# Transformer layer with chunked recurrence, latent attention and feed-forward block

A Trainium2 kernel in Tile, and a series of changes to it. Each change is traced through the code, then its result is given.

The input and each weight piece are split into a rounded high part and a remainder, and `in_tile` multiplies them on the Tensor engine into a PSUM accumulator of one bank. The halves of that accumulator are joined, scaled by the broadcast norm `rsB`, and for the recurrent branch mixed with the previous token by `shifted`. Keys, decays and values then feed a recurrence over four chunks of 64 tokens, while the latent branch builds queries and keys for eight causal softmax heads, and a feed-forward block closes the layer. Tiles of one tag share a fixed number of slots, for example 21 for `s4`, 5 for `t1` and 3 for `mm`. Dependencies recorded in the order of the code set waits between engines, and the list `pend` delays some work until the `flush()` at the end of a later `in_tile`.

## The inputs

The reference program's inputs, by name, type and shape:

~~~text
x: float32 [1, 256, 2048]
positions: int32 [1, 256]
attn_norm_g: float32 [1, 2048]
w_in: float32 [1, 2048, 4448]
rwkv_mu: float32 [1, 3360]
rwkv_w0: float32 [1, 1024]
rwkv_w2: float32 [1, 64, 1024]
rwkv_a0: float32 [1, 1024]
rwkv_a2: float32 [1, 64, 1024]
rwkv_g2: float32 [1, 160, 1024]
rwkv_k_k: float32 [1, 1024]
rwkv_k_a: float32 [1, 1024]
rwkv_r_k: float32 [1, 16, 64]
rwkv_gn_w: float32 [1, 1024]
rwkv_gn_b: float32 [1, 1024]
mla_q_norm_g: float32 [1, 512]
mla_w_uq: float32 [1, 512, 1536]
mla_kv_norm_g: float32 [1, 512]
mla_w_ukv: float32 [1, 512, 2048]
w_out: float32 [1, 2048, 2048]
ffn_norm_g: float32 [1, 2048]
ffn_w_gate: float32 [1, 2048, 5632]
ffn_w_up: float32 [1, 2048, 5632]
ffn_conv_w: float32 [1, 3, 5632]
ffn_conv_b: float32 [1, 5632]
ffn_w_down: float32 [1, 5632, 2048]
final_norm_g: float32 [2048]
~~~

## The kernel

This version passes the check below. Parts that the changes do not touch are left out, as marked.

~~~python
import math
from contextlib import ExitStack
import numpy as np
import concourse.bass as bass
import concourse.tile as tile
from concourse import mybir
from concourse._compat import with_exitstack
F32 = mybir.dt.float32
F32R = mybir.dt.float32r
BF16 = mybir.dt.bfloat16
I32 = mybir.dt.int32
AF = mybir.ActivationFunctionType
ALU = mybir.AluOpType
AX = mybir.AxisListType
P = 128
T = 256
DM = 2048
KT = DM // P
F = 5632
NFT = F // P
NIN = 35
EPS = 1e-6
GN_EPS = 64e-5
EXPH = math.exp(-0.5)
SC = 192.0 ** -0.5
MAGIC = 12582912.0
VOFF = {}
# ... lines 28 to 32 left out
NVEC = _o
C_ID, C_MK, C_CAUS, C_BLK, C_INVF, C_SGN, NCST = 0, 128, 256, 384, 386, 387, 388
def _two_pi_parts():
    from fractions import Fraction
    tp = Fraction(314159265358979323846264338327950288419716939937510, 10 ** 50) * 2
    out = []
    for lsb in (9, 21, 33):
        c = Fraction(int(tp * 2 ** lsb), 2 ** lsb)
        out.append(float(c))
        tp -= c
    c3r = Fraction(out[2]) + tp
    return out[0], out[1], out[2], float(c3r), float(tp)
@with_exitstack
def hybrid_layer(ctx: ExitStack, tc: tile.TileContext, a: dict, out: bass.AP):
    nc = tc.nc
    V, S, PE = nc.vector, nc.scalar, nc.tensor
    PSUM = bass.MemoryType.PSUM
    sb = ctx.enter_context(tc.tile_pool(name="sb", bufs=1))
    ps = ctx.enter_context(tc.tile_pool(name="ps", bufs=1, space=PSUM))
    dr = ctx.enter_context(tc.tile_pool(name="dr", bufs=1, space=bass.MemoryType.DRAM))
    uid = [0]
    def nm(s):
        uid[0] += 1
        return f"{s}{uid[0]}"
    NT2, NAT, NS4, NRAW, NHI, NLO, NMM, NCH, NT1 = 3, 2, 21, 3, 3, 3, 3, 3, 5
    def s4(dt=F32, n="s4"):
        return sb.tile([P, 1024], dt, tag="s4", name=nm(n), bufs=NS4)
    def sv(n):
        return sb.tile([P, 1024], F32, tag="sv", name=nm(n), bufs=3)
    def a8(n, dt=F32R):
        return sb.tile([P, 8, T], dt, tag="a8", name=nm(n), bufs=4)
    def hl4(n):
        return a8(n).rearrange("p (k s) t -> p k s t", s=2)
    def t1(n, w=T, dt=F32):
        return sb.tile([P, 260], dt, tag="t1", name=nm(n), bufs=NT1)[:, :w]
    def t2(n, w=T, dt=F32):
        return sb.tile([P, 384], dt, tag="t2", name=nm(n), bufs=NT2)[:, :w]
    def st(n, w):
        return sb.tile([P, 32], F32, tag="st", name=nm(n), bufs=8)[:, :w]
    def mm(n="mm"):
        return ps.tile([P, 512], F32, tag="mm", name=nm(n), bufs=NMM)
    def ch(n="ch"):
        return ps.tile([P, 512], F32, tag="ch", name=nm(n), bufs=NCH)
    def at(n="at"):
        return ps.tile([P, 512], F32, tag="at", name=nm(n), bufs=NAT)
    def con(shape, n, dt=F32):
        return sb.tile(shape, dt, name=n, bufs=1)
    pad = con([P, 8], "pad")
    nc.gpsimd.memset(pad, 0.0)
    xT = a["xT"]
    xs_ = [hl4("x") for _ in range(4)]
    pad2 = con([P, 8], "pad2")
    nc.gpsimd.memset(pad2, 0.0)
    vec = con([P, NVEC], "vec")
    cst = con([P, NCST], "cst")
    def vv(name, i, rows=slice(0, P)):
        return vec[rows, VOFF[name] + i:VOFF[name] + i + 1]
    ident = cst[:, C_ID:C_ID + P]
    gmask = cst[:, C_MK:C_MK + P]
    blk2 = cst[:, C_BLK:C_BLK + 2]
    nc.scalar.dma_start(vec, a["vec"])
    def piece(src, dst=None, eng=None):
        raw = sb.tile([P, 1024], F32, tag="raw", name=nm("raw"), bufs=NRAW)
        last_w[0] = nc.sync.dma_start(raw, src).ins
        if dst is None:
            hi = sb.tile([P, 1024], F32R, tag="hi", name=nm("hi"), bufs=NHI)
            lo = sb.tile([P, 1024], F32R, tag="lo", name=nm("lo"), bufs=NLO)
        else:
            hi, lo = (dst.rearrange("p k t -> p (k t)")[:, q * 1024:(q + 1) * 1024] for q in range(2))
        S.copy(hi, raw)
        sub = (eng or V).tensor_tensor(lo, raw, hi.bitcast(F32), ALU.subtract).ins
        if eng is None:
            last_lo[0] = sub
        return hi, lo
    def xsplit(g):
        raw = s4(n="xraw").rearrange("p (k t) -> p k t", k=4)
        nc.sync.dma_start(raw, xT[:, g * 4:(g + 1) * 4, :])
        for j in range(4):
            k = g * 4 + j
            h = xs_[g][:, j, 0, :]
            S.activation(h, raw[:, j, :], AF.Copy, scale=vv("ag", k))
            last_x[0] = V.scalar_tensor_tensor(xs_[g][:, j, 1, :], raw[:, j, :], vv("ag", k),
                                               h.bitcast(F32), ALU.mult, ALU.subtract).ins
        return raw
    last_w, last_lo, last_x = [None], [None], [None]
    pend = []
    def flush(every=False):
        now = [f for n, f in pend if n == 0 or every]
        pend[:] = [(n - 1, f) for n, f in pend if n > 0 and not every]
        for f in now:
            f()
    def prod_b(acc, pieces, act, kt0, n, first, last):
        hi, lo = pieces
        for j in range(n):
            PE.matmul(acc, hi[:, j * P:(j + 1) * P], act(kt0 + j), start=first and j == 0, stop=False,
                      skip_group_check=True)
        for j in range(n):
            PE.matmul(acc[:, :T], lo[:, j * P:(j + 1) * P], act(kt0 + j)[:, 0, :], start=False,
                      stop=last and j == n - 1, skip_group_check=True)
    def joined(dst, acc, scale, rows=slice(0, P)):
        S.copy(dst, acc[rows, T:])
        V.tensor_tensor(dst, acc[rows, :T], dst, ALU.add)
        V.tensor_tensor(dst, dst, scale[rows], ALU.mult)
    def prod_a(accs, pieces, act_hi, act_lo, kt0, n, first, last, tbs=(0, 1)):
        hi, lo = pieces
        for j in range(n):
            wh, wl = hi[:, j * 512:(j + 1) * 512], lo[:, j * 512:(j + 1) * 512]
            for tb in tbs:
                ah = act_hi(kt0 + j)[:, tb * P:(tb + 1) * P]
                al = act_lo(kt0 + j)[:, tb * P:(tb + 1) * P]
                PE.matmul(accs[tb], ah, wh, start=first and j == 0, stop=False)
                PE.matmul(accs[tb], ah, wl, start=False, stop=False)
                PE.matmul(accs[tb], al, wh, start=False, stop=last and j == n - 1)
    x_hl = lambda k: xs_[k // 4][:, k % 4, :, :]
    def in_tile(i, pf=mm):
        acc = pf()
        for h in range(2):
            eng = nc.gpsimd if h and 17 <= i < 25 else None
            prod_b(acc, piece(a["win"][i, h], eng=eng), x_hl, h * 8, 8, h == 0, h == 1)
        flush()
        return acc
    def rsqrt(src, scale, eps, w, eng=None, part=None):
        e = eng or nc.gpsimd
        m, y, t = st("rm", w), st("ry", w), st("rt", w)
        if part is None:
            e.tensor_scalar(m, src, 0.5 * scale, 0.5 * eps, ALU.mult, ALU.add)
        else:
            e.tensor_scalar(part, part, 0.5 * scale, 0.5 * eps, ALU.mult, ALU.add)
            e.tensor_scalar(m, src, 0.5 * scale, part, ALU.mult, ALU.add)
        e.tensor_scalar(y.bitcast(I32), m.bitcast(I32), -0.5, float(0x5f3759df - 2 ** 22 - 2 ** 31), ALU.mult, ALU.add)
        for _ in range(3):
            if e is V and w == 1:
                V.scalar_tensor_tensor(t, y, m, y, ALU.mult, ALU.mult)
            else:
                e.tensor_tensor(t, y, y, ALU.mult)
                e.tensor_tensor(t, t, m, ALU.mult)
            if e is V:
                V.scalar_tensor_tensor(y, t, -1.5, y, ALU.add, ALU.mult)
            else:
                e.tensor_scalar(t, t, -1.5, None, ALU.add)
                e.tensor_tensor(y, y, t, ALU.mult)
        return y
    def bcast(rs, dst, pf=ch, tf=t1):
        pb = pf("rsb")
        for tb in range(2):
            dg = tf("dg", P)
            V.tensor_scalar(dg, ident, rs[:, tb:tb + 1], None, ALU.mult)
            PE.matmul(pb[:, tb * P:(tb + 1) * P], ones, dg, start=True, stop=True)
        return V.tensor_copy(dst, pb[:, :T]).ins
    def sq_acc(pss, sq, first, last):
        for tb in range(2):
            PE.matmul(pss[tb][:, 0:2], sq[:, tb * P:(tb + 1) * P], ones[:, 0:2], start=first, stop=last)
    def sq_rs(pss, n):
        m = st("ssm", 2)
        for tb in range(2):
            V.tensor_copy(m[:, tb:tb + 1], pss[tb][:, 0:1])
        return rsqrt(m, 1.0 / n, EPS, 2)
    cosR = con([P, T], "cosR")
    sinR = con([P, T], "sinR")
    def rope_tables():
        rp = [t2("rp", 384) for _ in range(3)]
        wide = s4(n="rw")
        posi = s4(n="rposi")[:, 0:T]
        nc.gpsimd.dma_start(posi.bitcast(I32), a["pos"].broadcast_to([P, T]))
        c1, c2, c3, c3r, c4r = _two_pi_parts()
        tpi = 2.0 * math.pi
        ang, k0, kh, lo = (wide[:, i * T:(i + 1) * T] for i in range(4))
        w, sn, cn = (u[:, :T] for u in rp)
        with tc.issue_after(last_x[0]):
            V.tensor_copy(ang, posi.bitcast(I32))
        V.tensor_scalar(ang, ang, cst[:, C_INVF:C_INVF + 1], None, ALU.mult)
        def rnd(dst, src, scale):
            V.tensor_scalar(dst, src, scale, MAGIC, ALU.mult, ALU.add)
            V.tensor_scalar(dst, dst, MAGIC, None, ALU.subtract)
        def fms(k, c, x=ang, o=ang):
            V.scalar_tensor_tensor(o, k, -c, x, ALU.mult, ALU.add)
        e24, e12 = 2.0 ** 24, 2.0 ** 12
        rnd(k0, ang, 1.0 / (tpi * e24))
        fms(k0, c1 * e24)
        fms(k0, c2 * e24)
        rnd(kh, ang, 1.0 / (tpi * e12))
        fms(kh, c1 * e12)
        fms(kh, c2 * e12)
        fms(k0, c3 * e24)
        V.tensor_scalar(lo, kh, c3r * e12, None, ALU.mult)
        V.scalar_tensor_tensor(lo, k0, c4r * e24, lo, ALU.mult, ALU.add)
        V.tensor_tensor(w, ang, lo, ALU.subtract)
        rnd(w, w, 1.0 / tpi)
        fms(w, c1)
        fms(w, c2)
        V.tensor_tensor(ang, ang, lo, ALU.subtract)
        fms(w, c3r)
        V.tensor_scalar(ang, ang, 3.1415925, -3.1415925, ALU.min, ALU.max)
        S.activation(sinR, ang, AF.Sin, scale=cst[:, C_SGN:C_SGN + 1])
        S.activation(cn, ang, AF.Sin, scale=0.5)
        S.activation(cn, cn, AF.Square)
        V.tensor_scalar(cosR, cn, -2.0, 1.0, ALU.mult, ALU.add)
    def sigmoid_(t, rows=slice(0, P)):
        S.activation(t[rows], t[rows], AF.Tanh, scale=0.5)
        V.tensor_scalar(t[rows], t[rows], 0.5, 0.5, ALU.mult, ALU.add)
    ones = con([P, P], "ones")
    nc.gpsimd.memset(ones, 1.0)
    wps = at("wps")
    for _ in range(20):
        PE.matmul(wps[:, :P], ones, ones, start=True, stop=True)
    hb = [con([P, 260], f"hb{i}") for i in range(2)]
    for u in hb:
        nc.gpsimd.memset(u[:, 0:2], 0.0)
    hbn = [0]
    def hbuf():
        hbn[0] += 1
        return hb[hbn[0] % 2][:, 0:258]
    early = s4(n="early")
    cmask = early[:, 3 * T:4 * T]
    nc.gpsimd.memset(cmask, 1.0)
    nc.gpsimd.memset(cmask.rearrange("p (c t) -> p c t", t=64)[:, :, 0:1], 0.0)
    warm = st("warm", 2)
    S.activation(warm, ones[:, 0:2], AF.Sin)
    acc0 = [mm(), mm(), at()]
    pcs = {}
    wt0 = (0, 25, 26)
    ssx = st("ssx", 4)
    kacc = {}
    def sums(h):
        for tb in range(2):
            t, o = s4(n="xt"), h * 2 + tb
            nc.sync.dma_start(t, a["x"][tb * P:(tb + 1) * P, h * 1024:(h + 1) * 1024])
            S.activation(t, t, AF.Square, accum_out=ssx[:, o:o + 1])
    with tc.manual_schedule(engines={mybir.EngineType.SP}):
        for g in range(4):
            xsplit(g)
            if g == 0:
                nc.scalar.dma_start(cst, a["cst"])
            if g % 2 == 0:
                for i in range(2):
                    pcs[i, g // 2] = piece(a["win"][wt0[i], g // 2])
            for i in range(2):
                hl = tuple(u[:, (g % 2) * 512:(g % 2 + 1) * 512] for u in pcs[i, g // 2])
                prod_b(acc0[i], hl, x_hl, g * 4, 4, g == 0, g == 3)
        for h in range(2):
            prod_b(acc0[2], piece(a["win"][26, h]), x_hl, h * 8, 8, h == 0, h == 1)
        sums(0)
        kacc[0] = in_tile(1)
        dve0 = last_lo[0]
        sums(1)
        kacc[1] = in_tile(2, ch)
        rsB = sb.tile([P, T], F32, tag="rsB", name="rsB", bufs=1)
        V.tensor_tensor(ssx[:, 0:2], ssx[:, 0:2], ssx[:, 2:4], ALU.add)
        bcast(rsqrt(ssx[:, 0:2], 1.0 / DM, EPS, 2, V), rsB)
        kacc[2] = in_tile(3, ch)
        rope_tables()
        lora = s4(n="lora")
        nc.sync.dma_start(lora, a["lora"])
    om_mu = con([P, 27], "om_mu")
    nkk = con([P, 8], "nkk")
    hkk = con([P, 8], "hkk")
    hka = con([P, 8], "hka")
    om_ka = con([P, 8], "om_ka")
    hw0 = con([P, 16], "hw0")
    brk = con([P, 8, 2], "brk")
    with tc.issue_after(dve0):
        V.tensor_scalar(om_mu, vec[:, VOFF["mu"]:VOFF["mu"] + 27], -1.0, 1.0, ALU.mult, ALU.add)
        V.tensor_scalar(nkk, vec[:, VOFF["kk"]:VOFF["kk"] + 8], -1.0, None, ALU.mult)
        V.tensor_scalar(hkk, vec[:, VOFF["kk"]:VOFF["kk"] + 8], 0.5, None, ALU.mult)
        V.tensor_scalar(hka, vec[:, VOFF["ka"]:VOFF["ka"] + 8], 0.5, None, ALU.mult)
        V.tensor_scalar(om_ka, vec[:, VOFF["ka"]:VOFF["ka"] + 8], -0.5, 1.0, ALU.mult, ALU.add)
        V.tensor_scalar(hw0, vec[:, VOFF["w0"]:VOFF["w0"] + 16], 0.5, None, ALU.mult)
        V.tensor_tensor(brk, vec[:, VOFF["rk"]:VOFF["rk"] + 8].unsqueeze(2).broadcast_to([P, 8, 2]),
                        blk2.unsqueeze(1).broadcast_to([P, 8, 2]), ALU.mult)
    cmb = con([P, 3 * P], "cmb", BF16)
    nc.gpsimd.memset(cmb[:, P:2 * P], 0.0)
    idb = con([P, P], "idb", BF16)
    with tc.issue_after(dve0):
        for b in (0, 2):
            V.tensor_copy(cmb[:, b * P:(b + 1) * P], cst[:, C_CAUS:C_CAUS + P])
        V.tensor_copy(idb, ident)
    def shifted(acc, i, rows=slice(0, P), dst=None):
        h = hbuf()[:, 1:258]
        joined(h[rows, 1:257], acc, rsB, rows)
        o = t1("sh") if dst is None else dst
        S.activation(o[rows], h[rows, 1:257], AF.Copy, scale=om_mu[rows, i:i + 1])
        V.scalar_tensor_tensor(o[rows], h[rows, 0:256], vv("mu", i, rows), o[rows], ALU.mult, ALU.add)
        return o
    sg1 = con([P, T], "sg1")
    sg2 = con([P, T], "sg2")
    kpe = [con([P, T], f"kpe{h}") for h in range(2)]
    for h in range(2):
        nc.gpsimd.memset(kpe[h], 0.0)
    wa = shifted(acc0[0], 0, dst=early[:, 2 * T:3 * T])
    S.activation(wa[0:64], wa[0:64], AF.Tanh)
    shifted(acc0[1], 25, dst=sg1)
    sigmoid_(sg1)
    AR = [s4(n="AR").rearrange("p (g c s t) -> p g c s t", g=2, c=4, s=2) for _ in range(4)]
    BK = [s4(n="BK").rearrange("p (g c s t) -> p g c s t", g=2, c=4, s=2) for _ in range(4)]
    PC = con([P, 8, 4], "PC")
    def kv_(pp, g):
        return BK[pp][:, g, :, 0, :]
    def bv_(pp, g):
        return BK[pp][:, g, :, 1, :]
    def decay(pp):
        tw, ta, pi = (s4(n=u)[:, 0:2 * T] for u in ("tw", "ta", "pi"))
        pw, pa = ch("lw"), ch("la")
        for g in range(2):
            p = pp * 2 + g
            cs = slice(g * T, (g + 1) * T)
            for rows, dst in ((slice(0, 64), pw), (slice(64, 128), pa)):
                PE.matmul(dst[:, cs], lora[rows, p * P:(p + 1) * P], wa[rows], start=g == 0, stop=True,
                          skip_group_check=True)
        for g in range(2):
            p = pp * 2 + g
            cs = slice(g * T, (g + 1) * T)
            S.activation(tw[:, cs], pw[:, cs], AF.Tanh, bias=hw0[:, p:p + 1], scale=0.5)
            S.activation(ta[:, cs], pa[:, cs], AF.Tanh, bias=hw0[:, 8 + p:9 + p], scale=0.5)
        S.activation(tw, tw, AF.Copy, bias=0.5, scale=0.5)
        for g in range(2):
            cs = slice(g * T, (g + 1) * T)
            V.tensor_tensor_scan(tw[:, cs], cmask, tw[:, cs], 0.0, ALU.mult, ALU.add)
        S.activation(pi, tw, AF.Exp, scale=EXPH)
        S.activation(AR[pp][:, :, :, 1, :], tw.rearrange("p (g c t) -> p g c t", g=2, t=64), AF.Exp, scale=-EXPH)
        for g in range(2):
            p = pp * 2 + g
            cs = slice(g * T, (g + 1) * T)
            ta4, pi4 = (u[:, cs].rearrange("p (c t) -> p c t", c=4) for u in (ta, pi))
            V.scalar_tensor_tensor(bv_(pp, g), ta4, 1.0, pi4, ALU.add, ALU.mult)
            S.activation(ta[:, cs], ta[:, cs], AF.Identity, bias=om_ka[:, p:p + 1], scale=hka[:, p:p + 1])
            V.tensor_tensor(kv_(pp, g), ta4, pi4, ALU.mult)
        V.tensor_copy(PC[:, pp * 2:pp * 2 + 2, :], AR[pp][:, :, :, 1, 63])
    acc = acc0[2]
    kraw, ksw = early[:, 0:T], early[:, T:2 * T]
    joined(kraw[0:64], acc, rsB, slice(0, 64))
    shifted(acc, 26, rows=slice(64, 96), dst=sg2)
    sigmoid_(sg2, slice(64, 96))
    nc.gpsimd.dma_start(kraw[64:128], kraw[0:64])
    for j in range(4):
        nc.gpsimd.dma_start(ksw[j * 32:(j + 1) * 32], kraw[(j ^ 1) * 32 % 64:(j ^ 1) * 32 % 64 + 32])
    V.tensor_tensor(kraw, kraw, cosR, ALU.mult)
    V.tensor_tensor(ksw, ksw, sinR, ALU.mult)
    for h in range(2):
        hs = slice(h * 64, h * 64 + 64)
        V.tensor_tensor(kpe[h][hs], kraw[hs], ksw[hs], ALU.add)
    DP = (0, 0, 2, 4)
    ssP = ch("ssP")
    for p in range(8):
        pp, g = p // 2, p % 2
        for q in range(4):
            if DP[q] == p:
                decay(q)
        acc = kacc[p] if p in kacc else in_tile(1 + p)
        k = shifted(acc, 1 + p)
        kc = k.rearrange("p (c t) -> p c t", t=64)
        sq = t1("ksq")
        S.activation(sq, k, AF.Square, scale=vv("kk", p))
        def key_ss(p=p, sq=sq):
            for w in range(2):
                PE.matmul(ssP[:, w * 16 + p * 2:w * 16 + p * 2 + 2], sq[:, w * P:(w + 1) * P], blk2,
                          start=True, stop=True)
        pend.append((0, key_ss))
        V.scalar_tensor_tensor(AR[pp][:, g, :, 0, 1:64], kc[:, :, 1:64], nkk[:, p:p + 1],
                               AR[pp][:, g, :, 1, 0:63], ALU.mult, ALU.mult)
# ... lines 392 to 396 left out
    def key_norms():
        mt0 = st("mt0", 32)
        for h in range(2):
            for r in range(2):
                V.tensor_scalar(mt0[h * 64:h * 64 + 64].rearrange("p (w r q) -> p w r q", w=2, r=2)[:, :, r, :],
                                ssP[r * 64:r * 64 + 64, 0:32].rearrange("p (w q h) -> p w q h", w=2, h=2)[:, :, :, h],
                                1e-24, None, ALU.max)
        V.reciprocal(mtok, mt0)
    def key_norms_p():
        pmt = ch("pmt")
        PE.transpose(pmt[0:32, 0:P], mtok, ident)
        for pb in range(4):
            V.tensor_copy(Mp[pb * 32:(pb + 1) * 32, :], pmt[0:32, pb * 32:(pb + 1) * 32])
    pend.append((0, key_norms))
    BKt = []
    G1 = [[] for _ in range(4)]
    dL = dr.tile([P, 32, 32], F32, name="dL")
# ... lines 414 to 416 left out
    for p in range(8):
# ... lines 418 to 426 left out
        def bonus(p=p, pr=pr):
            for w in range(2):
                PE.matmul(boP[:, w * 16 + p * 2:w * 16 + p * 2 + 2], pr[:, w * P:(w + 1) * P], brk[:, p, :],
                          start=True, stop=True)
        def gram(p=p, pp=pp):
# ... lines 432 to 458 left out
            for c in range(3):
# ... lines 460 to 465 left out
                S.copy(BKt[c][:, pp * 2:pp * 2 + 2, :], pt[:, 0:T].rearrange("p (a t) -> p a t", a=2))
        pend.append((0, bonus))
        if g == 1:
            pend.append((0, gram))
    def bonus_rows():
        for r in range(2):
            V.tensor_copy(bon[:, r * 32:r * 32 + 32], boP[r * 64:r * 64 + 64, 0:32])
    pend.append((0, bonus_rows))
    TT = con([P, 32, 64], "TT")
    T11 = []
    Lps = []
    def solve_load():
        Lps.append(sv("Lp").rearrange("p (i t) -> p i t", i=32))
        nc.sync.dma_start(Lps[0], dL)
    def solve():
        Lp = Lps[0]
        Tq = sv("Tq").rearrange("p (s t) -> p s t", s=32)
        tm = t1("tm")
        nc.gpsimd.memset(Tq, 0.0)
        nc.gpsimd.memset(Tq.rearrange("p s t -> p (s t)")[:, 0:1024:33], 1.0)
        nc.gpsimd.memset(TT, 0.0)
        V.tensor_tensor(Lp, Lp, Mp.unsqueeze(1).broadcast_to([P, 32, 32]), ALU.mult)
        for i in range(31):
# ... lines 489 to 493 left out
        dT = dr.tile([P, 32, 32], F32, name="dT")
# ... lines 495 to 497 left out
        dU = dr.tile([2, 32, 32, 32], F32, name="dU")
        for h in range(2):
            T11.append(sv("T11").rearrange("p (q s) -> p q s", q=32))
        for h in range(2):
            nc.sync.dma_start(dU[h], tp[h * 64:h * 64 + 32])
        for h in range(2):
            nc.sync.dma_start(T11[h][64:96], dU[h].rearrange("q s t -> s q t"))
        for h in range(2):
            for b in range(2):
                k0 = h * 64 + b * 32
                nc.sync.dma_start(TT[k0:k0 + 32, :, b * 32:(b + 1) * 32], dT[k0:k0 + 32].rearrange("q s t -> s q t"))
    pend.append((0, solve_load))
    pend.append((1, solve))
    UV = [s4(n="UV").rearrange("p (e t) -> p e t", e=8) for _ in range(4)]
    for c in range(4):
        nc.gpsimd.memset(UV[c][64:128], 0.0)
    for pp in range(4):
        vt = []
        for g in range(2):
            vt.append(shifted(in_tile(17 + pp * 2 + g), 17 + pp * 2 + g))
        pt = ch("pv")
        for g in range(2):
            for w in range(2):
                PE.transpose(pt[:, (g * 2 + w) * P:(g * 2 + w + 1) * P], vt[g][:, w * P:(w + 1) * P], ident)
        ptv = pt.rearrange("p (g w t) -> p g w t", g=2, w=2)
        for w in range(2):
            for r in range(2):
                S.copy(UV[w * 2 + r][0:64, pp * 2:pp * 2 + 2, :], ptv[r * 64:r * 64 + 64, :, w, :])
    RT = sv("RT").rearrange("p (q s) -> p q s", q=32)
    for qh in range(2):
        pr_ = ch("pR")
        for q in range(16):
            qq = qh * 16 + q
            for h in range(2):
                o0 = h * 64 + 32
                PE.matmul(pr_[o0:o0 + 32, q * 32:(q + 1) * 32], G1[qq // 8][qq % 8 // 4][64:96, h * 4 + qq % 4, 32:64],
                          T11[h][64:96, qq, :], start=True, stop=True, tile_position=(64, o0))
        for h in range(2):
            o0 = h * 64 + 32
            V.tensor_tensor(RT[o0:o0 + 32, qh * 16:(qh + 1) * 16, :],
                            pr_[o0:o0 + 32].rearrange("p (q s) -> p q s", q=16),
                            mtok[o0:o0 + 32, qh * 16:(qh + 1) * 16].unsqueeze(2).broadcast_to([32, 16, 32]), ALU.mult)
    for qh in range(2):
        pr_ = ch("pT")
        for h in range(2):
            r0, o0 = h * 64 + 32, h * 64
            for q in range(16):
                qq = qh * 16 + q
                PE.matmul(pr_[o0:o0 + 32, q * 32:(q + 1) * 32], RT[r0:r0 + 32, qq, :],
                          TT[r0:r0 + 32, qq, 32:64], start=True, stop=True, tile_position=(r0, o0))
        for h in range(2):
            o0 = h * 64
# ... lines 550 to 552 left out
    ST = [con([P, 4, P], f"ST{hf}") for hf in range(2)]
    for hf in range(2):
        nc.gpsimd.memset(ST[hf], 0.0)
    XB = [sb.tile([P, 512], F32, tag="xs", name=nm("XB"), bufs=2).rearrange("p (a t) -> p a t", a=4) for _ in range(2)]
    for hf in range(2):
        nc.gpsimd.memset(XB[hf], 0.0)
    HS = (slice(0, 64), slice(64, 128))
    ylast = [None] * 4
    def chunk(c):
        w, r = c // 2, c % 2
        rs_ = HS[r]
        for hf in range(2):
            px = ch("px")
            py = ch("py")
            def pairs(dst, terms):
                for n, term in enumerate(terms):
                    for a_ in range(4):
                        p = hf * 4 + a_
                        for h in range(2):
                            lhsT, rhs = term(p, a_, h)
                            PE.matmul(dst[HS[h], a_ * 64:(a_ + 1) * 64], lhsT, rhs,
                                      start=n == 0 and a_ == 0, stop=True, skip_group_check=True)
            def state(s):
                return lambda p, a_, h: (AR[p // 2][:, p % 2, c, s, :], ST[hf][:, a_, HS[h]])
            def local(s):
                return lambda p, a_, h: (G1[c][hf][:, h * 4 + a_, s * 64:s * 64 + 64], UV[c][:, p, HS[h]])
# ... lines 579 to 603 left out
            for h in range(2):
                yv = yt[w][rs_, hf * 512:(hf + 1) * 512].rearrange("p (a h v) -> p a h v", a=4, h=2)
                ylast[c] = S.copy(yv[:, :, h, :], py[HS[h], 0:256].rearrange("p (a v) -> p a v", a=4)).ins
    def group_norm(w):
        y = yt[w]
# ... lines 609 to 616 left out
        V.tensor_reduce(va, sq.rearrange("p (h v) -> p h v", h=16), AX.X, ALU.add)
        rv = rsqrt(va, 1.0 / 64, GN_EPS, 16)
        V.tensor_tensor(y3, y3, rv.unsqueeze(2).broadcast_to([P, 16, 64]), ALU.mult)
        V.tensor_tensor(y, y, gnwb[0], ALU.mult)
        V.tensor_tensor(y, y, gnwb[1], ALU.add)
        bq = bon.rearrange("p (r w a h) -> p r w a h", r=2, w=2, h=2)
        for r in range(2):
            V.tensor_tensor(sq[HS[r]].rearrange("p (a h v) -> p a h v", a=8, h=2),
                            UV[w * 2 + r][0:64].rearrange("p a (h v) -> p a h v", h=2),
                            bq[:, r, w, :, :].unsqueeze(3).broadcast_to([64, 8, 2, 64]), ALU.mult)
        V.tensor_tensor(y, y, sq, ALU.add)
        for j in range(2):
            pg = ch("pgate")
            cs = slice(j * 512, (j + 1) * 512)
            PE.matmul(pg, sg1[:, w * P:(w + 1) * P], g2a[:, cs], start=True, stop=False)
            PE.matmul(pg, sg2[64:96, w * P:(w + 1) * P], g2b[64:96, cs], start=False, stop=True)
            V.tensor_tensor(y[:, cs], y[:, cs], pg, ALU.mult)
        for j in range(2):
            pt = ch("pyT")
            for k in range(4):
                PE.transpose(pt[:, k * P:(k + 1) * P], y[:, (j * 4 + k) * P:(j * 4 + k + 1) * P], ident)
            hv = yhi[0][j][:, :, w * P:(w + 1) * P]
            pv = pt.rearrange("p (k t) -> p k t", k=4)
            S.copy(hv, pv)
            V.tensor_tensor(ylo[0][j][:, :, w * P:(w + 1) * P], pv, hv.bitcast(F32), ALU.subtract)
    for c in range(4):
        chunk(c)
    cl, rrs, rrB = [], [], []
    def latent(x, gname, post):
        c_ = [s4(F32R, "cl").rearrange("p (k s t) -> p k s t", k=2, s=2) for _ in range(2)]
        ssum = t2("css")
        for j in range(4):
            acc = in_tile(27 + x * 4 + j)
            cr = t2("cr")
            joined(cr, acc, rsB)
            if j == 0:
                S.activation(ssum, cr, AF.Square)
            else:
                sq = t2("csq")
                S.activation(sq, cr, AF.Square)
                V.tensor_tensor(ssum, ssum, sq, ALU.add)
            h_, l_ = (c_[j // 2][:, j % 2, q, :] for q in range(2))
            S.activation(h_, cr, AF.Copy, scale=vv(gname, j))
            V.scalar_tensor_tensor(l_, cr, vv(gname, j), h_.bitcast(F32), ALU.mult, ALU.subtract)
        pss = at("pss")
        for tb in range(2):
            PE.matmul(pss[:, tb * 2:tb * 2 + 2], ssum[:, tb * P:(tb + 1) * P], ones[:, 0:2], start=True, stop=True)
        m = st("ssm", 2)
        V.tensor_copy(m, pss[:, 0:4:2])
        rr = con([P, 2], f"rr{x}")
        V.tensor_scalar(rr, rsqrt(m, 1.0 / 512, EPS, 2), post, None, ALU.mult)
        rb = con([P, T], f"rrB{x}")
        bcast(rr, rb, at, t2)
        rrs.append(rr)
        rrB.append(rb)
        cl.append(c_)
    latent(0, "qg", SC)
    latent(1, "kvg", 1.0)
    flush(True)
    qr = s4(n="qr").rearrange("p (h t) -> p h t", h=4)
    qs = sv("qs").rearrange("p (h t) -> p h t", h=4)
    qn, kn = a8("qn", F32), a8("kn", F32)
    vm = [s4(n="vm") for _ in range(2)]
    def y_hl(t, half, k):
        return t[1][:, k, :] if half else t[0][k // 4][:, k % 4, :]
    def up_b(src, i, x, dsts):
        pcs = piece(src[i])
        for j in range(2):
            acc = mm()
            prod_b(acc, (pcs[0][:, j * 512:(j + 1) * 512], pcs[1][:, j * 512:(j + 1) * 512]),
                   lambda k: cl[x][k // 2][:, k % 2, :, :], 0, 4, True, True)
            joined(dsts[j], acc, rrB[x])
    for i in range(4, 6):
        up_b(a["wuq"], i, 0, [qr[:, (i - 4) * 2 + j, :] for j in range(2)])
    for j in range(4):
        nc.gpsimd.dma_start(qs[j * 32:(j + 1) * 32], qr[(j ^ 1) * 32:(j ^ 1) * 32 + 32])
    V.tensor_tensor(qr, qr, cosR.unsqueeze(1).broadcast_to([P, 4, T]), ALU.mult)
    V.tensor_tensor(qs, qs, sinR.unsqueeze(1).broadcast_to([P, 4, T]), ALU.mult)
    V.tensor_tensor(qr, qr, qs, ALU.add)
    g2a = s4(n="g2a")
    g2b = s4(n="g2b")
    gnwb = [s4(n=n) for n in ("gnw", "gnb")]
    with tc.issue_after(ylast[1]):
        for t, n in zip(gnwb, ("gnw", "gnb")):
            nc.scalar.dma_start(t, a[n].broadcast_to([P, 1024]))
        nc.scalar.dma_start(g2a, a["g2"][0:P])
        nc.scalar.dma_start(g2b[64:96], a["g2"][P:160])
    yhi = [[s4(F32R, "yhi").rearrange("p (k t) -> p k t", k=4) for _ in range(2)], a8("yhi")]
    ylo = [[s4(F32R, "ylo").rearrange("p (k t) -> p k t", k=4) for _ in range(2)], a8("ylo")]
    for cc in range(2):
        accs = [mm() for _ in range(2)]
        for i in range(2):
            prod_a(accs, piece(a["wuv"][cc, i]), lambda k: cl[1][k // 2][:, k % 2, 0, :],
                   lambda k: cl[1][k // 2][:, k % 2, 1, :],
                   i * 2, 2, i == 0, i == 1)
        for tb in range(2):
            S.activation(vm[tb][:, cc * 512:(cc + 1) * 512], accs[tb], AF.Copy, scale=rrs[1][:, tb:tb + 1])
    soft = {}
    def scores(h):
        psc = at("psc")
        pe_ = t2("pexp", 384)
        mx, sm = st("mx", 2), st("sm", 2)
        PE.matmul(psc[:, 0:3 * P], idb, cmb, start=True, stop=True)
        for qb in range(2):
            nk = (qb + 1) * P
            ks = slice(qb * P, qb * P + nk)
            qsl = slice(qb * P, (qb + 1) * P)
            PE.matmul(psc[:, ks], qn[:, h, qsl], kn[:, h, 0:nk], start=False, stop=True,
                      skip_group_check=True)
            PE.matmul(psc[:, ks], qr[:, h // 2, qsl], kpe[h % 2][:, 0:nk], start=False, stop=True,
                      skip_group_check=True)
        for qb in range(2):
            ks = slice(qb * P, qb * P + (qb + 1) * P)
            V.tensor_reduce(mx[:, qb:qb + 1], psc[:, ks], AX.X, ALU.max, negate=True)
            S.activation(pe_[:, ks], psc[:, ks], AF.Exp, bias=mx[:, qb:qb + 1], accum_out=sm[:, qb:qb + 1])
        V.reciprocal(sm, sm)
        for qb in range(2):
            ks = slice(qb * P, qb * P + (qb + 1) * P)
            V.tensor_scalar(pe_[:, ks], pe_[:, ks], sm[:, qb:qb + 1], None, ALU.mult)
        soft[h] = pe_
    def attend(h):
        pe_ = soft.pop(h)
        pT = sb.tile([P, 512], F32, tag="xs", name=nm("pT"), bufs=2)
        ptp = ch("ptp")
        for b in range(3):
            PE.transpose(ptp[:, b * P:(b + 1) * P], pe_[:, b * P:(b + 1) * P], ident)
        S.copy(pT[:, 0:3 * P], ptp[:, 0:3 * P])
        po = ch("po")[:, :T]
        PE.matmul(po, vm[0][:, h * P:(h + 1) * P], pT[:, 0:T], start=True, stop=False)
        PE.matmul(po[:, P:T], vm[1][:, h * P:(h + 1) * P], pT[:, T:T + P], start=False, stop=True)
        S.copy(yhi[1][:, h, :], po)
        V.tensor_tensor(ylo[1][:, h, :], po, yhi[1][:, h, :].bitcast(F32), ALU.subtract)
# ... lines 749 to 751 left out
    def heads(*hs):
        for h in hs:
            scores(h)
            if h > 0:
                attend(h - 1)
# ... lines 757 to 761 left out
    def load_x1(c):
        t = s4(n="x1").rearrange("p (b n) -> p b n", b=2)
        with tc.issue_after(last_w[0]):
            nc.sync.dma_start(t, a["x"][:, c * 512:(c + 1) * 512].rearrange("(b p) n -> p b n", p=P))
        x1.append(t)
    ssf = st("ssf", 8)
    for half in range(2):
# ... lines 769 to 771 left out
        for c in range(4):
# ... lines 773 to 781 left out
            if half == 1:
                for tb in range(2):
                    scr = sb.tile([P, 512], F32, tag="xs", name=nm("scr"), bufs=2)
# ... lines 785 to 799 left out
    rs2B = sb.tile([P, T], F32, tag="rsB", name="rs2B", bufs=1)
# ... lines 801 to 818 left out
    for blk, nf in enumerate((24, 20)):
# ... lines 820 to 851 left out
        for c in range(4):
# ... lines 853 to 858 left out
            for tb in range(2):
# ... lines 860 to 867 left out
                scr = sb.tile([P, 512], F32, tag="xs", name=nm("scr"), bufs=2)
# ... lines 869 to 874 left out
def _consts():
# ... lines 876 to 886 left out
    c[:, C_INVF] = np.tile(inv, 4)
    c[:, C_SGN] = np.repeat([-1.0, 1.0, -1.0, 1.0], 32)
    return c
def pack(inp):
# ... lines 891 to 897 left out
    R, K_, V_ = w[:, 0:1024], w[:, 1024:2048], w[:, 2048:3072]
    W_, A_, G_ = w[:, 3072:3136], w[:, 3136:3200], w[:, 3200:3360]
    CQ, CKV, KPE = w[:, 3360:3872], w[:, 3872:4384], w[:, 4384:4448]
# ... lines 901 to 913 left out
    def btiles(m):
        n = m.shape[1] // P
        return m.reshape(4, P, n // 2, 2, P).transpose(2, 1, 3, 0, 4).reshape(n // 2, P, 1024)
# ... lines 917 to 920 left out
    def atiles(m):
        k, n = m.shape[0] // P, m.shape[1] // 512
        return m.reshape(k // 2, 2, P, n, 512).transpose(3, 0, 2, 1, 4).reshape(n, k // 2, P, 1024)
# ... lines 924 to 931 left out
def kernel(**inputs):
# ... lines 933 to 936 left out
    for name, arr in pack(inputs).items():
        arrays[f"in_{name}"] = arr
        aps[name] = nc.dram_tensor(f"in_{name}", arr.shape, mybir.dt.from_np(arr.dtype), kind="ExternalInput").ap()
    out = nc.dram_tensor("out_0", (T, DM), F32, kind="ExternalOutput").ap()
# ... lines 941 to 945 left out
~~~

## The check

Each version is built for the chip and then run in the instruction-level simulator with its race detector on. The run must end, and the outputs must be finite and agree with the reference within bounds. A version can fail by a data race (a PSUM bank conflict among them), a semaphore race, a deadlock, NaN or inf, wrong values, a read of memory that it has not written, or a refusal by the build. The simulator fills memory that was never written with NaN and refuses most reads of bytes that still belong to an earlier tile. Tile gives a tile its slot at its first write; tiles of one tag take their slots in the order in which the code first writes them, while other ready work may be reordered; a deadlock over slots is found when the kernel is built.

## Change 1, to the kernel above

~~~diff
--- before.py
+++ after.py
@@ -515,14 +515,16 @@
         vt = []
         for g in range(2):
             vt.append(shifted(in_tile(17 + pp * 2 + g), 17 + pp * 2 + g))
-        pt = ch("pv")
-        for g in range(2):
+        def values(pp=pp, vt=vt):
+            pt = ch("pv")
+            for g in range(2):
+                for w in range(2):
+                    PE.transpose(pt[:, (g * 2 + w) * P:(g * 2 + w + 1) * P], vt[g][:, w * P:(w + 1) * P], ident)
+            ptv = pt.rearrange("p (g w t) -> p g w t", g=2, w=2)
             for w in range(2):
-                PE.transpose(pt[:, (g * 2 + w) * P:(g * 2 + w + 1) * P], vt[g][:, w * P:(w + 1) * P], ident)
-        ptv = pt.rearrange("p (g w t) -> p g w t", g=2, w=2)
-        for w in range(2):
-            for r in range(2):
-                S.copy(UV[w * 2 + r][0:64, pp * 2:pp * 2 + 2, :], ptv[r * 64:r * 64 + 64, :, w, :])
+                for r in range(2):
+                    S.copy(UV[w * 2 + r][0:64, pp * 2:pp * 2 + 2, :], ptv[r * 64:r * 64 + 64, :, w, :])
+        pend.append((0, values))
     RT = sv("RT").rearrange("p (q s) -> p q s", q=32)
     for qh in range(2):
         pr_ = ch("pR")
~~~

The change wraps each value transpose and its copies into UV in a function values that is queued on pend instead of issued in place. Two things are to be checked: whether every values call, the one for the last pp included, is issued before chunk reads UV, and whether the t1 slots behind vt stay held until their values call has read them.

`pend.append((0, values))` stands after the two `in_tile` calls of its pp, and `flush()` runs at the end of each `in_tile`. The entries for pp = 0, 1 and 2 are therefore issued inside `in_tile` 19, 21 and 23. The entry for pp = 3 is queued after `in_tile` 24. The next `in_tile` is the one in `latent`, and `latent(0, "qg", SC)` stands below the loop that calls `chunk(c)`.

In chunk, `local` takes `UV[c][:, p, HS[h]]` on all 128 rows, for p up to 7. Rows 64 to 127 start with the memset's zeros. Rows 0 to 63 of p = 6 and 7 have no earlier writer, since their copies are traced after the reads. At least 32 `s4` tiles precede UV on 21 slots, so these bytes still belong to an older tile such as `xt`.

The two `sh` tiles in vt keep their `t1` slots until the transposes have read them. Each values call for pp = 0 to 2 precedes the next `shifted`, so two of five slots wait on it. That place holds, but chunk reads unfilled UV rows.

Verdict: it reads memory that it has not written, or goes out of bounds.

Result: the version read memory that it had not written, or went out of bounds.

~~~text
RuntimeError: Attempt to read data for sbuf tensor UV258_1608 (id: 237) accessed memory that's potentially conflicting with
  - xt44_341 (line 59, id: 53)
~~~

## Change 2, to the kernel above

~~~diff
--- before.py
+++ after.py
@@ -129,10 +129,21 @@
         for j in range(n):
             PE.matmul(acc[:, :T], lo[:, j * P:(j + 1) * P], act(kt0 + j)[:, 0, :], start=False,
                       stop=last and j == n - 1, skip_group_check=True)
-    def joined(dst, acc, scale, rows=slice(0, P)):
-        S.copy(dst, acc[rows, T:])
-        V.tensor_tensor(dst, acc[rows, :T], dst, ALU.add)
-        V.tensor_tensor(dst, dst, scale[rows], ALU.mult)
+    def prod_c(acc, pieces, act, kt0, n, first, last):
+        hi, lo = pieces
+        for j in range(n):
+            for s in range(2):
+                PE.matmul(acc[:, :T], hi[:, j * P:(j + 1) * P], act(kt0 + j)[:, s, :],
+                          start=first and j == 0 and s == 0, stop=False)
+        for j in range(n):
+            PE.matmul(acc[:, :T], lo[:, j * P:(j + 1) * P], act(kt0 + j)[:, 0, :], start=False,
+                      stop=last and j == n - 1)
+    def joined(dst, acc, scale):
+        S.copy(dst, acc[:, T:])
+        V.tensor_tensor(dst, acc[:, :T], dst, ALU.add)
+        V.tensor_tensor(dst, dst, scale, ALU.mult)
+    def scaled(dst, acc, scale, rows=slice(0, P)):
+        V.tensor_tensor(dst, acc[rows, :T], scale[rows], ALU.mult)
     def prod_a(accs, pieces, act_hi, act_lo, kt0, n, first, last, tbs=(0, 1)):
         hi, lo = pieces
         for j in range(n):
@@ -148,7 +159,7 @@
         acc = pf()
         for h in range(2):
             eng = nc.gpsimd if h and 17 <= i < 25 else None
-            prod_b(acc, piece(a["win"][i, h], eng=eng), x_hl, h * 8, 8, h == 0, h == 1)
+            prod_c(acc, piece(a["win"][i, h], eng=eng), x_hl, h * 8, 8, h == 0, h == 1)
         flush()
         return acc
     def rsqrt(src, scale, eps, w, eng=None, part=None):
@@ -268,17 +279,17 @@
                     pcs[i, g // 2] = piece(a["win"][wt0[i], g // 2])
             for i in range(2):
                 hl = tuple(u[:, (g % 2) * 512:(g % 2 + 1) * 512] for u in pcs[i, g // 2])
-                prod_b(acc0[i], hl, x_hl, g * 4, 4, g == 0, g == 3)
+                prod_c(acc0[i], hl, x_hl, g * 4, 4, g == 0, g == 3)
         for h in range(2):
-            prod_b(acc0[2], piece(a["win"][26, h]), x_hl, h * 8, 8, h == 0, h == 1)
+            prod_c(acc0[2], piece(a["win"][26, h]), x_hl, h * 8, 8, h == 0, h == 1)
         sums(0)
         kacc[0] = in_tile(1)
         dve0 = last_lo[0]
         sums(1)
         kacc[1] = in_tile(2, ch)
         rsB = sb.tile([P, T], F32, tag="rsB", name="rsB", bufs=1)
-        V.tensor_tensor(ssx[:, 0:2], ssx[:, 0:2], ssx[:, 2:4], ALU.add)
-        bcast(rsqrt(ssx[:, 0:2], 1.0 / DM, EPS, 2, V), rsB)
+        nc.gpsimd.tensor_tensor(ssx[:, 0:2], ssx[:, 0:2], ssx[:, 2:4], ALU.add)
+        bcast(rsqrt(ssx[:, 0:2], 1.0 / DM, EPS, 2), rsB)
         kacc[2] = in_tile(3, ch)
         rope_tables()
         lora = s4(n="lora")
@@ -306,9 +317,13 @@
         for b in (0, 2):
             V.tensor_copy(cmb[:, b * P:(b + 1) * P], cst[:, C_CAUS:C_CAUS + P])
         V.tensor_copy(idb, ident)
+    cmask = t1("cmask")
+    nc.gpsimd.memset(cmask, 1.0)
+    nc.gpsimd.memset(cmask.rearrange("p (c t) -> p c t", t=64)[:, :, 0:1], 0.0)
     def shifted(acc, i, rows=slice(0, P), dst=None):
-        h = hbuf()[:, 1:258]
-        joined(h[rows, 1:257], acc, rsB, rows)
+        h = t1("h", 257)
+        nc.gpsimd.memset(h[rows, 0:1], 0.0)
+        scaled(h[rows, 1:257], acc, rsB, rows)
         o = t1("sh") if dst is None else dst
         S.activation(o[rows], h[rows, 1:257], AF.Copy, scale=om_mu[rows, i:i + 1])
         V.scalar_tensor_tensor(o[rows], h[rows, 0:256], vv("mu", i, rows), o[rows], ALU.mult, ALU.add)
@@ -358,8 +373,8 @@
             V.tensor_tensor(kv_(pp, g), ta4, pi4, ALU.mult)
         V.tensor_copy(PC[:, pp * 2:pp * 2 + 2, :], AR[pp][:, :, :, 1, 63])
     acc = acc0[2]
-    kraw, ksw = early[:, 0:T], early[:, T:2 * T]
-    joined(kraw[0:64], acc, rsB, slice(0, 64))
+    kraw, ksw = t1("kraw"), t1("ksw")
+    scaled(kraw[0:64], acc, rsB, slice(0, 64))
     shifted(acc, 26, rows=slice(64, 96), dst=sg2)
     sigmoid_(sg2, slice(64, 96))
     nc.gpsimd.dma_start(kraw[64:128], kraw[0:64])
@@ -515,14 +530,16 @@
         vt = []
         for g in range(2):
             vt.append(shifted(in_tile(17 + pp * 2 + g), 17 + pp * 2 + g))
-        pt = ch("pv")
-        for g in range(2):
+        def values(pp=pp, vt=vt):
+            pt = ch("pv")
+            for g in range(2):
+                for w in range(2):
+                    PE.transpose(pt[:, (g * 2 + w) * P:(g * 2 + w + 1) * P], vt[g][:, w * P:(w + 1) * P], ident)
+            ptv = pt.rearrange("p (g w t) -> p g w t", g=2, w=2)
             for w in range(2):
-                PE.transpose(pt[:, (g * 2 + w) * P:(g * 2 + w + 1) * P], vt[g][:, w * P:(w + 1) * P], ident)
-        ptv = pt.rearrange("p (g w t) -> p g w t", g=2, w=2)
-        for w in range(2):
-            for r in range(2):
-                S.copy(UV[w * 2 + r][0:64, pp * 2:pp * 2 + 2, :], ptv[r * 64:r * 64 + 64, :, w, :])
+                for r in range(2):
+                    S.copy(UV[w * 2 + r][0:64, pp * 2:pp * 2 + 2, :], ptv[r * 64:r * 64 + 64, :, w, :])
+        pend.append((0, values))
     RT = sv("RT").rearrange("p (q s) -> p q s", q=32)
     for qh in range(2):
         pr_ = ch("pR")
@@ -648,7 +665,7 @@
         for j in range(4):
             acc = in_tile(27 + x * 4 + j)
             cr = t2("cr")
-            joined(cr, acc, rsB)
+            scaled(cr, acc, rsB)
             if j == 0:
                 S.activation(ssum, cr, AF.Square)
             else:
@@ -683,9 +700,9 @@
         pcs = piece(src[i])
         for j in range(2):
             acc = mm()
-            prod_b(acc, (pcs[0][:, j * 512:(j + 1) * 512], pcs[1][:, j * 512:(j + 1) * 512]),
+            prod_c(acc, (pcs[0][:, j * 512:(j + 1) * 512], pcs[1][:, j * 512:(j + 1) * 512]),
                    lambda k: cl[x][k // 2][:, k % 2, :, :], 0, 4, True, True)
-            joined(dsts[j], acc, rrB[x])
+            scaled(dsts[j], acc, rrB[x])
     for i in range(4, 6):
         up_b(a["wuq"], i, 0, [qr[:, (i - 4) * 2 + j, :] for j in range(2)])
     for j in range(4):
~~~

The change accumulates all three product terms in one PSUM half through prod_c and scaled, moves two statistics steps to GpSimd, puts cmask, h, kraw and ksw in t1, and queues values on pend. Two things are to be checked: whether the five t1 slots suffice while cmask and pending ksq tiles are live, and whether every values call is issued before chunk reads UV.

`cmask = t1("cmask")` holds one of NT1 = 5 slots until `decay(3)` at p = 4. For p = 0, 1 and 2 the accumulator comes from `kacc`, so the ksq tiles stay queued. At p = 2 the slots hold cmask, two ksq, h and sh, which is five. The third ksq takes h's slot: its Square reads `k`, which the last reader of h produces, so no circle forms. At p = 3 `in_tile(1 + p)` flushes all three `key_ss` before the next h is written. kraw and ksw end with the adds into `kpe`, before the loop. The five slots suffice.

values for pp = 0, 1 and 2 is issued by the `flush()` of the following pp's first `in_tile`. The entry for pp = 3 is queued after `in_tile` 24, and the next `in_tile` stands in `latent`, called below `chunk(c)`. `local` in chunk takes `UV[c][:, p, HS[h]]` with p up to 7. Rows 0 to 63 of p = 6 and 7 then have no writer, and the reused `s4` slot still shows bytes of an older tile such as `xt`.

Verdict: it reads memory that it has not written, or goes out of bounds.

Result: the version read memory that it had not written, or went out of bounds.

~~~text
RuntimeError: Attempt to read data for sbuf tensor UV280_1918 (id: 259) accessed memory that's potentially conflicting with
  - xt44_405 (line 59, id: 53)
~~~

## Change 3, to the kernel above

~~~diff
--- before.py
+++ after.py
@@ -129,10 +129,21 @@
         for j in range(n):
             PE.matmul(acc[:, :T], lo[:, j * P:(j + 1) * P], act(kt0 + j)[:, 0, :], start=False,
                       stop=last and j == n - 1, skip_group_check=True)
-    def joined(dst, acc, scale, rows=slice(0, P)):
-        S.copy(dst, acc[rows, T:])
-        V.tensor_tensor(dst, acc[rows, :T], dst, ALU.add)
-        V.tensor_tensor(dst, dst, scale[rows], ALU.mult)
+    def prod_c(acc, pieces, act, kt0, n, first, last):
+        hi, lo = pieces
+        for j in range(n):
+            for s in range(2):
+                PE.matmul(acc[:, :T], hi[:, j * P:(j + 1) * P], act(kt0 + j)[:, s, :],
+                          start=first and j == 0 and s == 0, stop=False)
+        for j in range(n):
+            PE.matmul(acc[:, :T], lo[:, j * P:(j + 1) * P], act(kt0 + j)[:, 0, :], start=False,
+                      stop=last and j == n - 1)
+    def joined(dst, acc, scale):
+        S.copy(dst, acc[:, T:])
+        V.tensor_tensor(dst, acc[:, :T], dst, ALU.add)
+        V.tensor_tensor(dst, dst, scale, ALU.mult)
+    def scaled(dst, acc, scale, rows=slice(0, P)):
+        V.tensor_tensor(dst, acc[rows, :T], scale[rows], ALU.mult)
     def prod_a(accs, pieces, act_hi, act_lo, kt0, n, first, last, tbs=(0, 1)):
         hi, lo = pieces
         for j in range(n):
@@ -148,7 +159,7 @@
         acc = pf()
         for h in range(2):
             eng = nc.gpsimd if h and 17 <= i < 25 else None
-            prod_b(acc, piece(a["win"][i, h], eng=eng), x_hl, h * 8, 8, h == 0, h == 1)
+            prod_c(acc, piece(a["win"][i, h], eng=eng), x_hl, h * 8, 8, h == 0, h == 1)
         flush()
         return acc
     def rsqrt(src, scale, eps, w, eng=None, part=None):
@@ -268,17 +279,17 @@
                     pcs[i, g // 2] = piece(a["win"][wt0[i], g // 2])
             for i in range(2):
                 hl = tuple(u[:, (g % 2) * 512:(g % 2 + 1) * 512] for u in pcs[i, g // 2])
-                prod_b(acc0[i], hl, x_hl, g * 4, 4, g == 0, g == 3)
+                prod_c(acc0[i], hl, x_hl, g * 4, 4, g == 0, g == 3)
         for h in range(2):
-            prod_b(acc0[2], piece(a["win"][26, h]), x_hl, h * 8, 8, h == 0, h == 1)
+            prod_c(acc0[2], piece(a["win"][26, h]), x_hl, h * 8, 8, h == 0, h == 1)
         sums(0)
         kacc[0] = in_tile(1)
         dve0 = last_lo[0]
         sums(1)
         kacc[1] = in_tile(2, ch)
         rsB = sb.tile([P, T], F32, tag="rsB", name="rsB", bufs=1)
-        V.tensor_tensor(ssx[:, 0:2], ssx[:, 0:2], ssx[:, 2:4], ALU.add)
-        bcast(rsqrt(ssx[:, 0:2], 1.0 / DM, EPS, 2, V), rsB)
+        nc.gpsimd.tensor_tensor(ssx[:, 0:2], ssx[:, 0:2], ssx[:, 2:4], ALU.add)
+        bcast(rsqrt(ssx[:, 0:2], 1.0 / DM, EPS, 2), rsB)
         kacc[2] = in_tile(3, ch)
         rope_tables()
         lora = s4(n="lora")
@@ -308,7 +319,7 @@
         V.tensor_copy(idb, ident)
     def shifted(acc, i, rows=slice(0, P), dst=None):
         h = hbuf()[:, 1:258]
-        joined(h[rows, 1:257], acc, rsB, rows)
+        scaled(h[rows, 1:257], acc, rsB, rows)
         o = t1("sh") if dst is None else dst
         S.activation(o[rows], h[rows, 1:257], AF.Copy, scale=om_mu[rows, i:i + 1])
         V.scalar_tensor_tensor(o[rows], h[rows, 0:256], vv("mu", i, rows), o[rows], ALU.mult, ALU.add)
@@ -359,7 +370,7 @@
         V.tensor_copy(PC[:, pp * 2:pp * 2 + 2, :], AR[pp][:, :, :, 1, 63])
     acc = acc0[2]
     kraw, ksw = early[:, 0:T], early[:, T:2 * T]
-    joined(kraw[0:64], acc, rsB, slice(0, 64))
+    scaled(kraw[0:64], acc, rsB, slice(0, 64))
     shifted(acc, 26, rows=slice(64, 96), dst=sg2)
     sigmoid_(sg2, slice(64, 96))
     nc.gpsimd.dma_start(kraw[64:128], kraw[0:64])
@@ -515,14 +526,17 @@
         vt = []
         for g in range(2):
             vt.append(shifted(in_tile(17 + pp * 2 + g), 17 + pp * 2 + g))
-        pt = ch("pv")
-        for g in range(2):
+        def values(pp=pp, vt=vt):
+            pt = ch("pv")
+            for g in range(2):
+                for w in range(2):
+                    PE.transpose(pt[:, (g * 2 + w) * P:(g * 2 + w + 1) * P], vt[g][:, w * P:(w + 1) * P], ident)
+            ptv = pt.rearrange("p (g w t) -> p g w t", g=2, w=2)
             for w in range(2):
-                PE.transpose(pt[:, (g * 2 + w) * P:(g * 2 + w + 1) * P], vt[g][:, w * P:(w + 1) * P], ident)
-        ptv = pt.rearrange("p (g w t) -> p g w t", g=2, w=2)
-        for w in range(2):
-            for r in range(2):
-                S.copy(UV[w * 2 + r][0:64, pp * 2:pp * 2 + 2, :], ptv[r * 64:r * 64 + 64, :, w, :])
+                for r in range(2):
+                    S.copy(UV[w * 2 + r][0:64, pp * 2:pp * 2 + 2, :], ptv[r * 64:r * 64 + 64, :, w, :])
+        pend.append((0, values))
+    flush(True)
     RT = sv("RT").rearrange("p (q s) -> p q s", q=32)
     for qh in range(2):
         pr_ = ch("pR")
@@ -648,7 +662,7 @@
         for j in range(4):
             acc = in_tile(27 + x * 4 + j)
             cr = t2("cr")
-            joined(cr, acc, rsB)
+            scaled(cr, acc, rsB)
             if j == 0:
                 S.activation(ssum, cr, AF.Square)
             else:
@@ -683,9 +697,9 @@
         pcs = piece(src[i])
         for j in range(2):
             acc = mm()
-            prod_b(acc, (pcs[0][:, j * 512:(j + 1) * 512], pcs[1][:, j * 512:(j + 1) * 512]),
+            prod_c(acc, (pcs[0][:, j * 512:(j + 1) * 512], pcs[1][:, j * 512:(j + 1) * 512]),
                    lambda k: cl[x][k // 2][:, k % 2, :, :], 0, 4, True, True)
-            joined(dsts[j], acc, rrB[x])
+            scaled(dsts[j], acc, rrB[x])
     for i in range(4, 6):
         up_b(a["wuq"], i, 0, [qr[:, (i - 4) * 2 + j, :] for j in range(2)])
     for j in range(4):
~~~

The change sums all three product terms in acc[:, :T] through prod_c and scaled, moves the rsB statistics to GpSimd, and queues values on pend with a flush(True) before RT. Two things are to be checked: whether every consumer of a prod_c accumulator reads only the half that prod_c writes, and whether all values calls are issued before chunk reads UV.

`prod_c` sends every matmul to `acc[:, :T]`: for each j two with hi, for s = 0 and 1, and one with lo. Two calls with n = 8 make 48 matmuls per `in_tile`, of which only the first has start set. The Trainium skill's page "PSUM — Partial Sum Buffer" says that such a first matmul clears its bank's written bits and overwrites, and that later ones add where the bit is set. `acc0[0]` and `acc0[1]` interleave, but each [P, 512] F32 tile fills its own 2 KiB bank. `shifted`, the kraw line, `latent` and `up_b` call `scaled`, which reads `acc[rows, :T]`, all of it written.

values for pp = 0, 1 and 2 is issued inside `in_tile` 19, 21 and 23. The entry for pp = 3 is queued after `in_tile` 24, and `flush(True)` issues it ahead of RT and `chunk(c)`. Each UV[c] then has rows 0 to 63 of p = 0 to 7 from the copies and rows 64 to 127 from the memset, and recorded dependencies hold chunk's reads behind both.

Verdict: it passes the check.

Result: the version passed the check.

## Change 4, on top of change 3

~~~diff
--- before.py
+++ after.py
@@ -662,7 +662,7 @@
         for j in range(4):
             acc = in_tile(27 + x * 4 + j)
             cr = t2("cr")
-            scaled(cr, acc, rsB)
+            joined(cr, acc, rsB)
             if j == 0:
                 S.activation(ssum, cr, AF.Square)
             else:
~~~

The change makes latent finish each in_tile accumulator with joined, which adds two halves of acc before scaling, instead of scaled. Two things are to be checked: whether the matmuls behind in_tile write both acc[:, :T] and acc[:, T:] before joined reads them, and whether the sum placed in cr counts each of the three product terms exactly once.

`in_tile` fills its accumulator with two calls of `prod_c`, n = 8 each. Every call issues 16 matmuls with hi and 8 with lo, and all 48 name `acc[:, :T]`, columns 0 to 255. `joined` begins with `S.copy(dst, acc[:, T:])`, which reads columns 256 to 511 of the same tile. None of the 48 matmuls writes those columns. The first such read comes in `latent(0, "qg", SC)` at j = 0, on the `mm` tile from `in_tile(27 + x * 4 + j)`, so the copy reads PSUM that has not been written.

The lower half already holds the whole sum: hi with s = 0, hi with s = 1, and lo with the high activations, each once. The add in `joined` therefore brings in no missing term, only the unwritten columns as a fourth addend. The Trainium skill's page "PSUM — Partial Sum Buffer" says that bytes of a bank which a matmul does not write keep their old data. A chip would add that old data into cr, so the fault is not the simulator's alone.

Verdict: it reads memory that it has not written, or goes out of bounds.

Result: the version read memory that it had not written, or went out of bounds.

~~~text
RuntimeError: Attempt to read data for psum tensor mm377_3164 (id: 99) accessed memory that's uninitialized
~~~

## Change 5, on top of change 3

~~~diff
--- before.py
+++ after.py
@@ -369,7 +369,7 @@
             V.tensor_tensor(kv_(pp, g), ta4, pi4, ALU.mult)
         V.tensor_copy(PC[:, pp * 2:pp * 2 + 2, :], AR[pp][:, :, :, 1, 63])
     acc = acc0[2]
-    kraw, ksw = early[:, 0:T], early[:, T:2 * T]
+    kraw, ksw = t1("kraw"), t1("ksw")
     scaled(kraw[0:64], acc, rsB, slice(0, 64))
     shifted(acc, 26, rows=slice(64, 96), dst=sg2)
     sigmoid_(sg2, slice(64, 96))
@@ -536,7 +536,6 @@
                 for r in range(2):
                     S.copy(UV[w * 2 + r][0:64, pp * 2:pp * 2 + 2, :], ptv[r * 64:r * 64 + 64, :, w, :])
         pend.append((0, values))
-    flush(True)
     RT = sv("RT").rearrange("p (q s) -> p q s", q=32)
     for qh in range(2):
         pr_ = ch("pR")
~~~

The change gives kraw and ksw their own t1 tiles instead of slices of early, and removes the flush(True) that stood before RT. Two things are to be checked: whether the five t1 slots can take kraw and ksw beside the other live t1 tiles, and whether the last values call on pend is issued before chunk reads UV.

`t1` has NT1 = 5 slots. In the version it starts from, `shifted` works through `hbuf`, and its calls for `wa`, `sg1` and `sg2` pass a dst, so they take no `t1` tile. The two dg tiles of `bcast` end with its matmuls. kraw and ksw live from `scaled(kraw[0:64], ...)` to the adds into `kpe`, which stand before the key loop. In that loop the peak among the printed tiles is at p = 2: two queued ksq, sh and the third ksq, four slots. kraw and ksw fit.

values for pp = 0, 1 and 2 is issued by the `flush()` in `in_tile` 19, 21 and 23. The entry for pp = 3 joins pend after `in_tile` 24. With `flush(True)` gone, the following `in_tile` is the one in `latent`, called below the loop over `chunk(c)`. `local` in chunk takes all rows of `UV[c][:, p, HS[h]]`, with p up to 7. Rows 0 to 63 of p = 6 and 7 have no writer before that, and the `s4` slot, reused after 21 tiles, still carries an older tile such as `xt`.

Verdict: it reads memory that it has not written, or goes out of bounds.

Result: the version read memory that it had not written, or went out of bounds.

~~~text
RuntimeError: Attempt to read data for sbuf tensor UV260_1877 (id: 239) accessed memory that's potentially conflicting with
  - xt44_405 (line 59, id: 53)
~~~

## Change 6, on top of change 3

~~~diff
--- before.py
+++ after.py
@@ -288,8 +288,8 @@
         sums(1)
         kacc[1] = in_tile(2, ch)
         rsB = sb.tile([P, T], F32, tag="rsB", name="rsB", bufs=1)
-        nc.gpsimd.tensor_tensor(ssx[:, 0:2], ssx[:, 0:2], ssx[:, 2:4], ALU.add)
-        bcast(rsqrt(ssx[:, 0:2], 1.0 / DM, EPS, 2), rsB)
+        V.tensor_tensor(ssx[:, 0:2], ssx[:, 0:2], ssx[:, 2:4], ALU.add)
+        bcast(rsqrt(ssx[:, 0:2], 1.0 / DM, EPS, 2, V), rsB)
         kacc[2] = in_tile(3, ch)
         rope_tables()
         lora = s4(n="lora")
@@ -662,7 +662,7 @@
         for j in range(4):
             acc = in_tile(27 + x * 4 + j)
             cr = t2("cr")
-            scaled(cr, acc, rsB)
+            joined(cr, acc, rsB)
             if j == 0:
                 S.activation(ssum, cr, AF.Square)
             else:
@@ -697,9 +697,9 @@
         pcs = piece(src[i])
         for j in range(2):
             acc = mm()
-            prod_c(acc, (pcs[0][:, j * 512:(j + 1) * 512], pcs[1][:, j * 512:(j + 1) * 512]),
+            prod_b(acc, (pcs[0][:, j * 512:(j + 1) * 512], pcs[1][:, j * 512:(j + 1) * 512]),
                    lambda k: cl[x][k // 2][:, k % 2, :, :], 0, 4, True, True)
-            scaled(dsts[j], acc, rrB[x])
+            joined(dsts[j], acc, rrB[x])
     for i in range(4, 6):
         up_b(a["wuq"], i, 0, [qr[:, (i - 4) * 2 + j, :] for j in range(2)])
     for j in range(4):
~~~

The change returns the rsB statistics to the Vector engine, has latent use joined instead of scaled, and has up_b use prod_b with joined. Two things are to be checked: whether up_b's prod_b fills both accumulator halves that joined adds, and whether the accumulator that in_tile hands to latent has acc[:, T:] written before joined copies it.

In `up_b`, `prod_b` issues four matmuls with hi on `act(kt0 + j)`, a [P, 2, T] operand, so each covers all 512 columns of acc. The first has start set. Four more with lo add into `acc[:, :T]`. The lower half then holds two terms and the upper half the third, and `joined` adds them once each. That place holds.

`in_tile` still calls `prod_c`. Its two calls with n = 8 issue 48 matmuls, all into `acc[:, :T]`, columns 0 to 255. `latent` passes this tile to `joined(cr, acc, rsB)`, whose first line is `S.copy(dst, acc[:, T:])`, columns 256 to 511. The matmuls that fill this accumulator never reach them. `latent(0, "qg", SC)` stands above the first `up_b` in the code, so the copy at j = 0 meets an `mm` tile whose upper half is unwritten. The lower half alone is already the full sum, and a chip would add the bank's old contents to it. The copy in `latent` reads PSUM that was not written.

Verdict: it reads memory that it has not written, or goes out of bounds.

Result: the version read memory that it had not written, or went out of bounds.

~~~text
RuntimeError: Attempt to read data for psum tensor mm377_3161 (id: 99) accessed memory that's uninitialized
~~~
